# A change to a kernel

A Trainium2 kernel in raw Bass. Each change is traced through the code before it is run; then its result is given, and at the end why.

## The inputs

From the reference program:

~~~python
D_MODEL = 2048
BATCH = 1
SEQ = 256
DEPTH = 2
N_A = DEPTH // 2
N_B = DEPTH - N_A
A_QK_DIM = 128
A_V_DIM = 2 * A_QK_DIM
A_HEADS = D_MODEL // A_V_DIM
A_WIDTH = A_HEADS * A_V_DIM
B_HEAD_DIM = 128
B_HEADS = D_MODEL // B_HEAD_DIM
B_WIDTH = B_HEADS * B_HEAD_DIM
BLOCK = 128
NEG = -1e30
EPS = 1e-5
DN_ALPHA = (2.0 * DEPTH) ** 0.25
DN_BETA = (8.0 * DEPTH) ** -0.25
DEPTH_2 = 1
GRID_W = 64
CTX_LEN = 256
N_MIXERS = 2
S5_GROUP = 16
S5_GROUPS = D_MODEL // S5_GROUP
S5_STATE = 64
S5_DT_MIN = 0.001
S5_DT_MAX = 0.1
HG_HEADS = 16
HG_DK = D_MODEL // HG_HEADS
HG_DV = D_MODEL // HG_HEADS
HG_CHUNK = 32
MLP_HIDDEN = 4 * D_MODEL
NORM_EPS = 1e-6
_drawn_inputs = setup_inputs
def setup_inputs(seed=0):
    out = dict(first_inputs(seed))
    for name, value in second_inputs(seed + 1).items():
        if name != "x":
            out[name + "_2"] = value
    return out
def setup_inputs(seed=0):
    import zlib
    import numpy as np
    out = dict(_drawn_inputs(seed))
    spreads = {}
    factors = {'b_mod': 5.731,
     'a_lam_q1': 7.892,
     'a_lam_k1': 8.0,
     'a_lam_q2': 8.0,
     'a_lam_k2': 6.597,
     'a_subln_g': 25.873,
     'kv_b_mod': 8.0,
     'ctx_2': 83.456,
     'c_ctx_2': 158.848,
     'norm_mix_pre_2': 3.799,
     'norm_mix_post_2': 4.011,
     'norm_mlp_pre_2': 3.584,
     'norm_mlp_post_2': 4.133,
     's5_a_re_2': 200.0,
     's5_a_im_2': 3.732,
     's5_log_dt_2': 4.764,
     's5_b_re_2': 4.348,
     's5_b_im_2': 4.294,
     's5_c_re_2': 4.315,
     's5_c_im_2': 4.269}
    for name, (base, spread) in spreads.items():
        noise = np.random.default_rng([zlib.crc32(name.encode()), seed]).standard_normal(out[name].shape)
        drawn = base * np.exp(spread * noise) if base else spread * noise
        out[name] = __import__('jax').numpy.asarray(drawn.astype(out[name].dtype))
    for name, factor in factors.items():
        out[name] = (out[name] * factor).astype(out[name].dtype)
    return out
~~~

## The kernel

This version passes the check below. Parts that the changes do not touch are left out, as marked.

~~~python
import math
from contextlib import ExitStack
import concourse.bass as bass
from concourse import mybir
F32 = mybir.dt.float32
F32R = mybir.dt.float32r
ALU = mybir.AluOpType
ACT = mybir.ActivationFunctionType
AX = mybir.AxisListType.X
MUL, ADD, SUB, MAX, MIN = ALU.mult, ALU.add, ALU.subtract, ALU.max, ALU.min
D = 2048
KT = 16
ALPHA = 4.0 ** 0.25
LAM_INIT = 0.8 - 0.6 * math.exp(-0.3 * 0)
QK_SCALE = 128.0 ** -0.5
GELU_C = math.sqrt(2.0 / math.pi)
NSLOT = 6
SLOTF = 2048
DOUBLINGS = 10
GA, GD, GC, GM, GV = (0, 1, 2), (0, 1, 2, 3), (5, 6), (4,), (0, 1, 2, 3, 5, 6)
GL, GT, GO = (0, 1), (2, 3), (2, 3, 5, 6)
class Turns:
    def __init__(self):
        self.at, self.turn, self.had = {}, {}, {}
    def use(self, key, group, dmas=1):
        k = self.turn.get(group, 0)
        self.turn[group] = k + 1
        place = group[k % len(group)]
        self.had[place] = self.had.get(place, 0) + dmas
        self.at[key] = (place, self.had[place])
class Order:
    def __init__(self, sems):
        self.sems, self.n, self.own = sems, {}, None
    def up(self, name):
        self.n[name] = self.n.get(name, 0) + 1
        self.own = (self.sems[name], self.n[name])
        return self.sems[name], 1
MODS = ([("m0s", nt) for nt in range(0, 32, 4)] + [("m2a", nt) for nt in range(0, 32, 4)]
        + [("m0g", nt) for nt in range(32, 48, 4)] + [("m1s", nt) for nt in range(0, 32, 4)]
        + [("kv", nt) for nt in range(0, 32, 4)] + [("m1g", nt) for nt in range(32, 48, 4)]
        + [("m2b", nt) for nt in range(32, 64, 4)] + [("m2d", nt) for nt in range(64, 80, 4)]
        + [("m2c", nt) for nt in range(80, 96, 4)])
MOD_END = {g: max(j for j, (h, _) in enumerate(MODS) if h == g) for g, _ in MODS}
MOD_FIRST = {g: min(j for j, (h, _) in enumerate(MODS) if h == g) for g, _ in MODS}
MOD_GROUPS = sorted(MOD_END, key=MOD_END.get)
MOD_OFF = {"m2": 0, "m2x": 96, "m0": 128, "kv": 176, "m1": 208}
MOD_OF = {"m0s": "m0", "m0g": "m0", "m2a": "m2", "m2b": "m2", "m2d": "m2", "m2c": "m2", "m1s": "m1", "m1g": "m1", "kv": "kv"}
MOD_AT_PRE = {**{pn: 8 + pn for pn in range(8)}, 9: 16, 11: 17}
MOD_AT_BL = {0: 18, 9: 19, 10: 20, 19: 21, 20: 22}
MOD_AT_A = {8: 23}
# ... lines 51 to 57 stand in the diff
TILES_FIRST, TILES_B, TILE_M2A = 24, 36, 166
U_TILES = 8
G_TILES = {1 + 10 * p + s: (16 * (N_PRE + 1 + p) + 2 * s, 16 * (N_PRE + 1 + p) + 2 * s + 2) for p in range(3) for s in range(8)}
GATE_OUT = {9 + 10 * p: N_PRE + 1 + p for p in range(3)}
FRONT = [(kind, 0, p) for kind in ("wout0", "q", "g", "k", "v", "wout1") for p in range(4)]
GLU = [(kind, 0, p) for p in range(4) for kind in ("value", "gate")]
# ... lines 64 to 74 stand in the diff
OPERAND = {"pre": 0, N_Q: 1, N_K: 2, N_GLU: 3, N_MLP: 4}
def tiles_by(part):
    return TILES_B + -(-(16 * N_PRE - TILES_B) * part // 96)
KK_AFTER = [min(16 * N_PRE, tiles_by(6 * (ch + 1)) + 2) for ch in range(16)]
def mod_done(group):
    return MOD_GROUPS.index(group) + 1
def tables():
    ring, bank = Turns(), Turns()
    slots = tuple(range(NSLOT))
    def load(*key):
        for q in range(4):
            ring.use((*key, q), slots)
    def mod(j):
        load("mod", j)
        bank.use(("mod", j), GM)
    def step(n):
        for q in range(4):
            if (n, q) in DVE_PART:
                ring.use(("mod", *DVE_PART[n, q]), slots)
            ring.use(("step", n, q), slots)
            if n in MOD_IN:
                ring.use(("mod", MOD_IN[n], q), slots)
        for b in range(2):
            bank.use(("step", n, b), GD)
        if n in MOD_IN:
            bank.use(("mod", MOD_IN[n]), GM)
        if n in MOD_AT_STEP:
            mod(MOD_AT_STEP[n])
    def tile(i):
        pn, k = divmod(i, 16)
        if k == 0:
            for b in range(2):
                bank.use(("proj", pn, b), GD if pn < N_PRE else GL)
        if k % 4 == 0:
            ring.use(("proj", pn, k // 4), slots)
    for i in range(3):
        bank.use(("cols", i), GA)
    for j in range(8):
        mod(j)
        if j == 4:
            bank.use(("lam",), GA)
    for k in range(8):
        bank.use(("xt", 0, k), GV)
    for i in range(16 * N_PRE):
        pn, k = divmod(i, 16)
        tile(i)
        if pn == 1 and k < 8:
            for s in (2 * k, 2 * k + 1):
                bank.use(("st", "bc"[s // 8], s % 8), GC)
        for ch in range(16):
            if KK_AFTER[ch] == i + 1:
                bank.use(("kk", ch), GC)
        if k == 15 and pn in MOD_AT_PRE:
            mod(MOD_AT_PRE[pn])
    bank.use(("fu",), GC)
    for i in range(U_TILES):
        tile(16 * N_PRE + i)
    bank.use(("ss", 0), GC)
    for pc in range(8):
        tile(16 * N_PRE + U_TILES + pc)
        bank.use(("u", 0, pc), GC)
    for b in range(32):
        for r in range(2):
            bank.use(("bl", b, r), GC)
        for i in range(*G_TILES.get(b, (0, 0))):
            tile(i)
        if b:
            bank.use(("vc", b - 1), GT)
        if b in MOD_AT_BL:
            mod(MOD_AT_BL[b])
    bank.use(("vc", 31), GT)
    for t in range(21):
        if 0 <= t - 5 < 16:
            bank.use(("ao", t - 5), GC)
        if 0 <= t - 4 < 16:
            bank.use(("at", t - 4), GT)
        if t < 16:
            bank.use(("as", t), GL)
        if t in MOD_AT_A:
            mod(MOD_AT_A[t])
        if t >= 17:
            bank.use(("bc", "m0g", t - 17), GC)
    for layer in range(2):
        for k in range(8) if layer == 0 else (7,):
            bank.use(("oT", layer, k), (GO, GA)[layer])
        for n in (range(0, N_W1), range(N_W1, N_GLU))[layer]:
            if n in (N_Q, N_K):
                for k in range(8):
                    bank.use(("xt", STEPS[n][0], k), GA)
            if n == N_K:
# ... lines 165 to 173 left out
        for t in range(35):
# ... lines 175 to 180 left out
            if t in MOD_AT_B:
                mod(MOD_AT_B[t])
# ... lines 183 to 200 left out
    for n in range(N_GLU, NS):
# ... lines 202 to 205 left out
        if n == N_MLP - 1:
# ... lines 207 to 209 left out
def build(nc, A, out):
    ctx = ExitStack()
    with ctx:
        ring_t, bank_t = tables()
        names = ["rows", "x", "ctx", "hc", "kk", "lam", "sub", "b", "c", "ar", "ai", "dt", "ms0", "ms1", "cl0", "cl1", "toep", "out", "bcg", "bcb",
                 "zf", "x_out", "x_back", "te0", "te1", "te2", "te3", "st0", "st1", "st2", "p0", "p1", "p2", "p3", "x1",
                 "dve", "act", "pool",
                 "ident", "cin", "cexp", "cact", "dtexp", "lam_cols", "scol", "mod_sum", "mod_bias", "Bbar", "taken", "half",
# ... lines 218 to 221 left out
        S = {n: ctx.enter_context(nc.semaphore(n)) for n in names}
# ... lines 223 to 266 left out
        AH, AL, AW = (second.enter_context(nc.sbuf_tensor(n_, [128, 4096], F32R)) for n_ in ("att_hi", "att_lo", "att_w_hi"))
# ... lines 268 to 271 left out
        HH, HL, DH, DL = (sbr(n_, 4096) for n_ in ("in_hi", "in_lo", "hid_hi", "hid_lo"))
# ... lines 273 to 309 left out
        for name, src, n in vecs:
            col[name] = pos
            r = 0
            while r < n:
                tile, p0 = (pos + r) // 128, (pos + r) % 128
                m = min(n - r, 128 - p0)
                row_copies.append((reg(tile * 128, 128)[p0:p0 + m, :], src[r:r + m, :]))
# ... lines 317 to 322 left out
        for g2 in range(2):
            sd_dst = reg(tile * 128, 128)[p0:p0 + 16, :].rearrange("p (m g h) -> p m g h", m=4, g=2)
            row_copies.append((sd_dst[:, :, g2, :], sd_src[g2]))
# ... lines 326 to 336 left out
        def mod_acc(j):
            i = DVE_NO[j] % 2
# ... lines 339 to 464 left out
        exs = [sm[:, 1024 + 512 * j_:1536 + 512 * j_] for j_ in range(2)]
# ... lines 466 to 498 left out
        part_of = [key for key in ring_t.at if key[0] == "mod" and key[-1] < 3 and key[1] not in DVE_MOD]
        part_no = {key: i + 1 for i, key in enumerate(part_of)}
        def spent(key):
# ... lines 502 to 510 left out
            if key[1] in DVE_MOD:
                return S["dtaken"], 4 * DVE_NO[key[1]] + key[2] + 1
            return (S["taken"], part_no[key]) if key[-1] < 3 else filled(*key[:-1])
        def sync_program(sp):
            order = list(ring_t.at)
            held = {}
            def place(*key):
# ... lines 518 to 521 left out
                assert order.pop(0) == key
                return slot(*key), LANDED[i]
            def load(key, W, k0, n0, q):
                dst, sem = place(*key, q)
                if key[0] == "step" and N_GLU <= key[1] < N_MLP:
# ... lines 527 to 529 left out
            def load_w(key, W, k0, n0):
                for q in range(4):
                    if key[0] == "step" and (key[1], q) in DVE_PART:
                        j, c = DVE_PART[key[1], q]
# ... lines 534 to 552 left out
            for b in range(32):
                for i in range(*G_TILES.get(b, (0, 0))):
# ... lines 555 to 580 left out
            def step(n):
# ... lines 582 to 584 left out
                elif kind == "out":
# ... lines 586 to 588 left out
            for n in range(N_W1):
# ... lines 590 to 595 left out
            for t in range(35):
                if t in MOD_AT_B:
                    mod(MOD_AT_B[t])
            for n in range(N_W1, N_GLU):
                step(n)
                if n == N_W1:
# ... lines 602 to 656 left out
        def gpsimd_program(g):
# ... lines 658 to 664 left out
            def proj_out(pnl):
                buf, name, _ = stage(pnl)
# ... lines 667 to 734 left out
            for b in range(32):
                if b in (0, *GATE_OUT):
                    pn = GATE_OUT.get(b, N_PRE)
# ... lines 738 to 766 left out
        def scalar_program(a):
# ... lines 768 to 812 left out
            def round_of(n, last=False):
                for h in range(8 * n + 4, 8 * n + (8 if last else 12)):
                    if h == 8 * n + 11:
                        finish(n)
                        if n == N_MLP - 1:
# ... lines 818 to 827 left out
            def finish(n):
# ... lines 829 to 836 left out
                elif kind == "g":
# ... lines 838 to 842 left out
                elif kind == "k":
# ... lines 844 to 847 left out
                elif kind == "v":
# ... lines 849 to 853 left out
                elif kind == "value":
# ... lines 855 to 859 left out
                elif kind == "gate":
# ... lines 861 to 865 left out
                elif kind == "out" and gr == 0:
# ... lines 867 to 869 left out
                elif kind == "out" and gr == 3 and p:
                    mlp_squares(p - 1)
                elif kind == "in":
# ... lines 873 to 889 left out
            def mod(j):
                a.wait_ge(*filled("mod", j))
                if j:
                    a.wait_ge(S["mod_sum"], max(i for i in range(j) if i not in DVE_MOD) + 1)
# ... lines 894 to 908 left out
            def tile(i):
# ... lines 910 to 913 left out
                elif i >= 16 * N_PRE + NG:
                    a.wait_ge(*tile_done(i - NG))
                elif NT <= i < 16 * N_PRE:
# ... lines 917 to 990 left out
            for b in range(33):
# ... lines 992 to 1000 left out
                for i in range(*G_TILES.get(b + 1, (0, 0))):
# ... lines 1002 to 1034 left out
            for n in range(N_W1):
# ... lines 1036 to 1040 left out
                elif n == N_K:
                    a.preload_act_table_set(logs)
                    a.wait_ge(*filled("step", N_K - 1, 1))
# ... lines 1044 to 1048 left out
                round_of(n, n in (N_Q - 1, N_W1 - 1))
# ... lines 1050 to 1053 left out
            for t in range(35):
# ... lines 1055 to 1066 left out
                if t in MOD_AT_B:
                    mod(MOD_AT_B[t])
# ... lines 1069 to 1072 left out
                if t > 30:
                    w_hi(8 * N_W1 + t - 31)
            to_T(1, 7)
            for n in range(N_W1, N_GLU):
# ... lines 1077 to 1140 left out
            for n in range(N_GLU, N_MLP):
# ... lines 1142 to 1149 left out
            w_hi(8 * N_MLP + 3)
# ... lines 1151 to 1157 left out
            a.wait_ge(S["xn"], 2)
            split_in("mlp", raw, pcol, M("m2", 48), 4, HHk)
            for n in range(N_MLP, NS):
                round_of(n)
                if n in ROW_AT:
                    bcast("mlp", row_mlp)
            mlp_squares(3)
            rsqrt(st[:, 0:2], st[:, 2:4], st[:, 4:6], 8)
        def vector_program(v):
            o = Order(S)
            def tt(dst, x, y, op, *to):
                return v.tensor_tensor(dst, x, y, op).then_inc(*(to or o.up("dve")))
            def ts(dst, x, s1, s2, o1, o2, *to):
                if s2 is None:
                    return v.tensor_scalar(dst, x, s1, None, o1).then_inc(*(to or o.up("dve")))
                return v.tensor_scalar(dst, x, s1, s2, o1, o2).then_inc(*(to or o.up("dve")))
            def stt(dst, x, s1, y, o1, o2, *to):
                return v.scalar_tensor_tensor(out=dst, in0=x, scalar=s1, in1=y, op0=o1, op1=o2
                                              ).then_inc(*(to or o.up("dve")))
            def copy(dst, src, *to):
                return v.tensor_copy(dst, src).then_inc(*(to or o.up("dve")))
            def recip(dst, src, *to):
                return v.reciprocal(dst, src).then_inc(*(to or o.up("dve")))
            def empty(*key):
                o.own = emptied(*key)
                return o.own[0], 1
            def own():
                v.wait_ge(*o.own)
            def newton(dst, var, tmp, r, *to):
                v.wait_ge(S["rs0"], r + 1)
                tt(tmp, dst, dst, MUL)
                own()
                tt(tmp, tmp, var, MUL)
                own()
                ts(tmp, tmp, -0.5, 1.5, MUL, ADD)
                own()
                tt(dst, dst, tmp, MUL, *to)
            def turned_in(which, dst, acol_, bcol_):
                for k2 in range(0, 8, 2):
                    v.wait_ge(*filled("xt", which, k2))
                    if k2 == 0:
                        own()
                    for j in range(2):
                        k = 2 * k2 + j
                        ts(dst[:, k, :], bank("xt", which, k2)[:, 256 * j:256 * j + 256], acol_[:, k:k + 1], bcol_[:, k:k + 1],
                           MUL, ADD, *(empty("xt", which, k2) if j else o.up("dve")))
                    yield k2
            def to_T(layer, *part):
                for k2 in part or range(8):
                    v.wait_ge(S["oth"], 8 * layer + k2 + 1)
                    tt(ALk[:, 2 * k2:2 * k2 + 2, :], bank("oT", layer, k2)[:, :].rearrange("p (j n) -> p j n", j=2),
                       AHk[:, 2 * k2:2 * k2 + 2, :], SUB, *empty("oT", layer, k2))
            def w_lo(h):
                if h >= 8 * NS:
                    return
                v.wait_ge(S["whi"], h + 1)
                tt(lo_half(h), raw_half(h), whi(h), SUB, *o.up("wlo"))
            def in_lo(dst, hi_, src, q, n):
                v.wait_ge(S["hhi"], 4 * OPERAND[n] + q + 1)
                own()
                tt(quarter(dst, q), quarter(src, q), quarter(hi_, q), SUB, *o.up("hlo"))
            def split_in(which, raw_, acol_, bcol_, hi_, dst, n, first=8 * NS):
                for k2 in turned_in(which, raw_, acol_, bcol_):
                    if k2:
                        v.wait_ge(*emptied("xt", which, k2 - 1))
                        in_lo(dst, hi_, raw_, k2 // 2 - 1, n)
                        w_lo(first + k2 // 2 - 1)
                v.wait_ge(*emptied("xt", which, 7))
                in_lo(dst, hi_, raw_, 3, n)
                w_lo(first + 3)
            def round_of(n, last=False):
                for h in range(8 * n + 4, 8 * n + (8 if last else 12)):
                    if h == 8 * n + 8 and N_GLU + 2 < n < N_MLP and n % 2:
                        by_row(aN, (n - N_GLU) // 2 - 1, row_mix, "gsq", "mix")
                    if h == 8 * n + 11:
                        finish(n)
                        if n == N_MLP - 1:
                            continue
                    w_lo(h)
                    if n in (N_Q, N_Q + 1):
# ... lines 1238 to 1245 stand in the diff
                t2, c = i // 8, i // 2 % 4
                cs = slice(512 * c, 512 * c + 512)
                if i == 0:
                    v.wait_ge(S["bcg"], 16 * 2)
                    v.wait_ge(S["bcb"], 16)
                own()
                if i % 2 == 0:
                    tt(xv[:, t2, cs], xv[:, t2, cs], lnG0[c], MUL)
                else:
                    tt(xv[:, t2, cs], xv[:, t2, cs], lnB[:, cs], ADD, *o.up("ln" if c == 3 else "dve"))
            def by_row(dst, p, row, squared, spread_, js=range(2)):
                cs = slice(512 * p, 512 * p + 512)
                v.wait_ge(*emptied("bc", spread_, 3))
# ... lines 1259 to 1270 stand in the diff
                to = o.up("dtaken" if k % 4 == 3 else "dve")
                if k == 0:
                    ts(mod_acc(j), w_k, c_k, None, MUL, None, *to)
                else:
                    stt(mod_acc(j), w_k, c_k, mod_acc(j), MUL, ADD, *to)
            def finish(n):
                kind, gr, p = STEPS[n]
                cs = slice(512 * p, 512 * p + 512)
                bs_ = step_banks(n)
                if kind in ("wout0", "wout1"):
                    if p == 0:
                        v.wait_ge(*emptied("bc", "m0g" if n == 0 else "m1g", 3))
                        v.wait_ge(S["x1" if n == 0 else "x_back"], 16)
                    for j, b in enumerate(bs_):
                        v.wait_ge(*filled("step", n, j))
                        own()
                        tt(res_tmp, b, bcA[:, cs], MUL, *empty("step", n, j))
                        own()
                        stt(xv[:, j, cs], xv[:, j, cs], ALPHA, res_tmp, MUL, ADD)
                        own()
                        v.bn_stats(bs[:, j, p, :], xv[:, j, cs]).then_inc(*o.up("dve"))
                elif kind == "g":
                    for j, b in enumerate(bs_):
                        v.wait_ge(S["gsil"], 2 * p + j + 1)
                        tt(gN[1][:, j, cs], b, exb[j], MUL, *empty("step", n, j))
                elif kind == "gate":
                    for j in range(2):
                        v.wait_ge(*emptied("step", n, j))
                        own()
                        tt(aN[:, j, cs], aN[:, j, cs], exs[j], MUL, *o.up("gated"))
                elif kind == "out" and gr:
                    for j, b in enumerate(bs_):
                        v.wait_ge(*filled("step", n, j))
                        if gr == 1:
                            v.wait_ge(*emptied("step", n - 8, j))
                        own()
                        tt(yN[:, j, cs], b, yN[:, j, cs], ADD, *empty("step", n, j))
                    if gr == 3 and p:
                        by_row(yN, p - 1, row_mlp, "ysq", "mlp")
                elif kind == "in":
                    i = 2 * (4 * gr + p)
                    for j in range(2):
                        sq = SQ[:, 512 * j:512 * j + 512]
                        v.wait_ge(*emptied("step", n, j))
                        tt(sq, sq, sq, MUL, *o.up("relu2"))
                    for j in range(2):
                        k = 4 * p + 2 * j
                        v.wait_ge(S["hidhi"], i + j + 1)
                        own()
                        tt(DLk[:, k:k + 2, :], SQ[:, 512 * j:512 * j + 512].rearrange("p (k n) -> p k n", k=2), DHk[:, k:k + 2, :], SUB,
                           *o.up("hid"))
            def mod_bias(group):
                j = MOD_END[group]
                first_nt = MODS[MOD_FIRST[group]][1]
                bias, boff = MOD_BIAS[group]
                n = MODS[j][1] + 4 - first_nt
                base = MOD_OFF[MOD_OF[group]] + first_nt
                v.wait_ge(S["mod_sum"], j + 1)
                if group == "m2a":
                    pr = MB0[:, 256:320].rearrange("p (n v) -> p v n", v=2)
                    tt(MODC[:, 0:32], pr[:, 0, :], C(bias, 0, 32), ADD)
                    tt(MODC[:, 96:128], pr[:, 1, :], C(bias, 0, 32), ADD, *o.up("mod_bias"))
                else:
                    tt(MODC[:, base:base + n], MB0[:, base:base + n], C(bias, boff + first_nt, n), ADD, *o.up("mod_bias"))
            def project(pnl):
                if pnl < 24:
                    return
                buf, name, before = stage(pnl)
                key = ("proj", pnl // 2, pnl % 2)
                g2 = GXB[pnl % 2].rearrange("p (t n) -> p t n", t=2)
                v.wait_ge(S["gsig"], pnl - 23)
                tt(g2, g2, SUBG[:, :].unsqueeze(1).to_broadcast([128, 2, 256]), MUL)
                if before:
                    v.wait_ge(S[name], 16 * before)
                own()
                tt(buf, bank(*key)[:, :], GXB[pnl % 2], MUL, *empty(*key))
            for i in range(3):
                m = min(128, ncol - 128 * i)
                v.wait_ge(*filled("cols", i))
                copy(cols[:, 128 * i:128 * i + m], bank("cols", i)[:, 0:m], *empty("cols", i))
# ... lines 1351 to 1363 left out
            def discretise():
# ... lines 1365 to 1404 left out
                for _ in range(DOUBLINGS):
# ... lines 1406 to 1476 left out
            for _ in discretise():
# ... lines 1478 to 1633 left out
            def bl(b):
                if b > 1:
                    v.wait_ge(*filled("bl", b - 2, 1))
                for _ in cmul(Bb[:, 0], Bb[:, 1], L2v, 4, 8, 4 * b, *bls[b % 2], bt, False, "blm"):
# ... lines 1638 to 1693 left out
                    p, s_ = a_p(i), a_stat(i)
                    bv = bank("as", i)[:, :].rearrange("p (c s) -> p c s", c=2)[:, :, 0:w_]
                    v.wait_ge(*filled("as", i))
                    if i > 3:
                        v.wait_ge(*filled("at", i - 4))
                    if i > 5:
                        v.wait_ge(*emptied("ao", i - 6))
                    own()
                    stt(p, distm[:, t2, 0:w_].unsqueeze(1).to_broadcast([128, 2, w_]), -(2.0 ** (-(h + 1))), bv, MUL, ADD,
                        *empty("as", i))
                    own()
                    v.tensor_reduce(s_[:, 0:2], p, AX, MAX, negate=True).then_inc(*o.up("amax"))
                if t >= 17:
                    w_lo(t - 17)
            v.wait_ge(*emptied("ao", 15))
            ts(ssq_a, ssq_a, 1.0 / 256, 1e-5, MUL, ADD, *o.up("var"))
            rs = st[:, 192:208]
            newton(rs, ssq_a, st[:, 224:240], 1)
            v.wait_ge(S["p3"], 16)
            own()
            for h in range(9):
                for t2 in range(2 if h < 8 else 0):
                    oh = oN[0][:, t2, 256 * h:256 * h + 256]
                    stt(oh, oh, rs[:, 2 * h + t2:2 * h + t2 + 1], gN[0][:, t2, 256 * h:256 * h + 256], MUL, MUL,
                        *o.up("on" if t2 else "dve"))
                if h in (2, 4, 6):
                    to_T(0, h // 2 - 1)
            to_T(0, 3, 4, 5, 6, 7)
            def layer_norm(l):
                mv = st[:, 0:4].rearrange("p (t s) -> p t s", t=2)
                own()
                for t2 in range(2):
                    v.bn_aggr(mv[:, t2, :], bs[:, t2, :, :].rearrange("p c s -> p (c s)")).then_inc(*o.up("dve"))
                own()
                ts(st[:, 4:6], mv[:, :, 1], 1e-5, None, ADD, None, *o.up("var"))
                newton(st[:, 6:8], st[:, 4:6], st[:, 8:10], 2 + l)
                if l == 0:
                    own()
                    for t2 in range(2):
                        ts(xv[:, t2, :], xv[:, t2, :], mv[:, t2, 0:1], st[:, 6 + t2:7 + t2], SUB, MUL, *o.up("xhat"))
                    return
                v.wait_ge(S["bcg"], 16 * 3)
                v.wait_ge(S["bcb"], 16 * 2)
                for t2 in range(2):
                    for op, sc_, row in ((SUB, mv[:, t2, 0:1], lnG), (MUL, st[:, 6 + t2:7 + t2], lnB)):
                        own()
                        for hf in range(2):
                            cs = slice(1024 * hf, 1024 * hf + 1024)
                            stt(xv[:, t2, cs], xv[:, t2, cs], sc_, row[:, cs], op, MUL if op is SUB else ADD,
                                *o.up("ln" if hf and op is MUL else "dve"))
            v.memset(ones, 1.0).then_inc(*o.up("ones"))
            for n in range(N_W1):
                if n == N_Q:
                    layer_norm(0)
                    mod_bias("m1s")
                    own()
                    stt(sc1, M("m1", 16), 1.0, C("lng"), ADD, MUL)
                    stt(q_shift, M("m1", 16), 1.0, C("lnb"), ADD, MUL)
                    own()
                    tt(q_shift, q_shift, M("m1", 0), ADD, *o.up("scol"))
                    split_in("q", h_raw["q"], sc1, q_shift, AHk, ALk, N_Q, 8 * n)
                    scan_ctx(2)
                elif n == N_K:
                    v.wait_ge(*emptied("xt", "q", 7))
                    v.wait_ge(*filled("step", N_K - 1, 1))
                    own()
                    ts(sc1, M("kv", 16), 1.0, None, ADD, None, *o.up("scol"))
                    split_in("k", h_raw["k"], sc1, M("kv", 0), AHk, ALk, N_K)
                    v.wait_ge(*filled("zf"))
                    v.wait_ge(S["zf"], 32)
                    tt(zz, bank("zf")[:, 0:32].rearrange("p (t h) -> p t h", t=2), bf.unsqueeze(1).to_broadcast([128, 2, 16]), ADD,
                       *empty("zf"))
                    own()
                    ts(tz, zz, -1.0, None, MUL, None)
                    own()
                    tt(tz, tz, zz, MIN, *o.up("zt"))
                    ts(lf, zz, 0.0, None, MIN, None)
                    v.wait_ge(S["zl"], 1)
                    own()
                    tt(lf, lf, tz, SUB, *o.up("lf"))
                round_of(n, n in (N_Q - 1, N_W1 - 1))
                if n == N_K - 1:
                    mod_bias("kv")
                elif n == N_K + 6:
                    mod_bias("m1g")
            v.wait_ge(*filled("nFT"))
            ts(nFT[0:16, :], bank("nFT")[0:16, 0:256], -1.0, None, MUL, None, *empty("nFT"))
            v.wait_ge(*filled("FN"))
            copy(FN, bank("FN")[:, 0:32].rearrange("p (t h) -> p t h", t=2), *empty("FN"))
            for t in range(35):
                if 0 <= t - 3 < 32:
                    i = t - 3
                    h, t2 = i // 2, i % 2
                    s_ = stat2[:, 4 * (i % 4):4 * (i % 4) + 4]
                    cs = slice(128 * h, 128 * h + 128)
                    v.wait_ge(S["fexp"], i + 1)
                    recip(s_[:, 2:3], s_[:, 1:2])
                    v.wait_ge(*filled("fo", i))
                    own()
                    stt(oN[1][:, t2, cs], bank("fo", i)[:, 0:128], s_[:, 2:3], gN[1][:, t2, cs], MUL, MUL, *empty("fo", i))
                if 0 <= t - 1 < 32:
                    i = t - 1
                    h, t2 = i // 2, i % 2
                    w_ = 128 * (t2 + 1)
                    p, s_ = wk2[:, i % 4, 0:w_], stat2[:, 4 * (i % 4):4 * (i % 4) + 4]
                    v.wait_ge(*filled("fs", i))
                    if i > 3:
                        v.wait_ge(*filled("ft", i - 4))
                    own()
# ... lines 1803 to 1810 stand in the diff
                    w_lo(8 * N_W1 + t - 31)
            to_T(1, 7)
            v.tensor_reduce(of_row, ident[:, :].rearrange("p (c q) -> p q c", q=8), AX, ADD).then_inc(*o.up("dve"))
            v.memset(sm[:, 1168:1424], 0.0).then_inc(*o.up("dve"))
            own()
            for t2 in range(2):
                for a_ in range(4):
                    v.tensor_reduce(to_chunk[:, t2, a_, t2, :], ident[:, :].rearrange("p (c q) -> p c q", q=8), AX, ADD
                                    ).then_inc(*o.up("dve"))
            for n in range(N_W1, N_GLU):
                round_of(n, n == N_GLU - 1)
            layer_norm(1)
            v.wait_ge(S["mod_sum"], 48)
            v.wait_ge(S["sq"], 2)
            for t2 in range(2):
                ts(ss_rows[:, t2, :], of_row, ss_lat[:, t2:t2 + 1], None, MUL, None, *o.up("ss_rows"))
            u_norm(1)
            v.wait_ge(S["hc"], 16 * 8)
            turn(1)
            for pc in range(8):
                u_piece(1, pc)
            for f in range(2):
                copy(state(f, 0), halved(stA, f))
            for f in range(2):
                for k in range(31):
                    vk = VL[:, f, k].rearrange("p r (v d) -> p v r d", v=2)
                    own()
                    tt(halved(t_2, f), state(f, k)[:, :, ::-1], halved(LS8[:, :], f), MUL)
                    tt(halved(t_1, f), state(f, k), halved(LR8[:, :], f), MUL)
                    if k == 0:
                        v.wait_ge(*emptied("vl", f, 7))
                    own()
                    tt(halved(t_1, f), halved(t_1, f), vk, ADD)
                    own()
                    tt(state(f, k + 1), halved(t_1, f), halved(t_2, f), ADD, *o.up("step"))
            def gelu_cube(q):
                z, e_ = gelu_at(q)
                v.wait_ge(S["gq"], q + 1)
                ts(e_, e_, 0.044715, 1.0, MUL, ADD)
                own()
                tt(e_, e_, z, MUL, *o.up("gx"))
            def gelu_gate(q):
                z, e_ = gelu_at(q)
                v.wait_ge(S["gs"], q + 1)
                own()
                tt(z, z, e_, MUL, *o.up("gz"))
            for q in range(2):
                gelu_cube(q)
            for q in range(2):
                gelu_gate(q)
            for i in range(1, 4, 2):
                v.wait_ge(*filled("y", 1, i))
                copy(y_place(1, i), y_bank(1, i), *empty("y", 1, i))
                if i == 1:
                    for q in range(2):
                        in_lo(HLk, HHk, zT, q, N_GLU)
                    for h in range(8 * N_GLU, 8 * N_GLU + 4):
                        w_lo(h)
            for k in range(4, 8, 2):
                v.wait_ge(*filled("z", k))
                for g2 in range(2):
                    copy(z_place(k, g2), z_bank(k, g2), *(empty("z", k) if g2 else o.up("dve")))
            for q in range(2, 4):
                gelu_cube(q)
            for q in range(2, 4):
                gelu_gate(q)
                in_lo(HLk, HHk, zT, q, N_GLU)
            mod_bias("m2b")
            own()
            tt(pcol, M("m2", 32), C("npost"), MUL, *o.up("pcol"))
            for n in range(N_GLU, N_MLP):
                round_of(n)
            def row_factors(dst, row, squared, spread_, r):
                by_row(dst, 3, row, squared, spread_, (0,))
                v.wait_ge(S[squared], 8)
                v.reduce_sum(st[:, 2:4], ssq_g.rearrange("p (t n) -> p t n", t=2), AX).then_inc(*o.up("dve"))
                own()
                ts(st[:, 2:4], st[:, 2:4], 1.0 / D, 1e-6, MUL, ADD, *o.up("var"))
                by_row(dst, 3, row, squared, spread_, (1,))
                newton(st[:, 0:2], st[:, 2:4], st[:, 4:6], r)
                own()
            def add_scaled(src, i):
                t2, cs = row_halves[i]
                stt(xv[:, t2, cs], src[:, t2, cs], st[:, t2:t2 + 1], xv[:, t2, cs], MUL, ADD, *o.up("xres"))
            def x_factor(t2):
                newton(st[:, 12 + t2:13 + t2], st[:, 2 + t2:3 + t2], st[:, 4 + t2:5 + t2], 6 + t2)
                own()
                ts(diag[t2], ident[:, :], st[:, 12 + t2:13 + t2], None, MUL, None, *o.up("xn"))
            def x_var(t2):
                v.wait_ge(S["xsq"], 2 * t2 + 2)
                ts(st[:, 2 + t2:3 + t2], ssq_x[:, 2 * t2:2 * t2 + 1], ssq_x[:, 2 * t2 + 1:2 * t2 + 2], 1.0 / D, ADD, MUL)
                own()
                ts(st[:, 2 + t2:3 + t2], st[:, 2 + t2:3 + t2], 1e-6, None, ADD, None, *o.up("var"))
            row_factors(aN, row_mix, "gsq", "mix", 5)
            for i in range(4):
# ... lines 1906 to 1912 stand in the diff
            stt(pcol, M("m2", 64), 1.0, C("mpre"), ADD, MUL, *o.up("scol"))
            x_var(1)
            x_factor(1)
            split_in("mlp", raw, pcol, M("m2", 48), HHk, HLk, N_MLP)
            for n in range(N_MLP, NS):
                round_of(n)
                if n == max(SUMS_AT) + 1:
                    mod_bias("m2c")
                    own()
                    tt(pcol2, M("m2", 80), C("mpost"), MUL, *o.up("pcol"))
            row_factors(yN, row_mlp, "ysq", "mlp", 8)
            for i in range(4):
                add_scaled(yN, i)
        def tensor_program(p):
            def mm(dst, l_, r_, start, stop):
                return p.matmul(dst, l_, r_, start=start, stop=stop, skip_group_check=True)
            def tr(dst, src, k=128):
                return p.transpose(dst, src, ident[0:k, 0:k])
            said = {}
            def room(*key):
                i = bank_t.at[key][0]
                if i in said:
                    p.wait_ge(*emptied(*said[i]))
                said[i] = key
            def sums(j):
                group, nt = MODS[j]
                if j in DVE_MOD:
                    p.wait_ge(S["dtaken"], 4 * DVE_NO[j] + 4)
                    p.wait_ge(S["ones"], 1)
                else:
                    p.wait_ge(*emptied("mod", j))
                ended = sum(1 for g_ in MOD_GROUPS if MOD_END[g_] < j)
                if j == MOD_FIRST[group] and ended:
                    p.wait_ge(S["mod_bias"], ended)
                c_ = mod_c(j)
                for i in range(4):
                    c0 = 256 + 2 * (nt + i) if group == "m2a" else mod_base(j) + i
                    rows, by = (mod_acc(j), ones) if j in DVE_MOD else (ROWS, sel[:, c_])
                    t = mm(MB0[:, c0:c0 + c_.stop - c_.start], rows[:, 128 * i:128 * i + 128], by, True, True)
                t.then_inc(S["mod_sum"], 1)
            def mod(j):
                if j and j - 1 != MOD_END["m0s"] and j - 1 not in SUMS_AT.values():
                    sums(j - 1)
                for q in range(4):
                    mod_part(j, q)
            def mod_part(j, q):
                w = chunk("mod", j, q)
                p.wait_ge(*landed("mod", j, q))
                if q == 0:
                    room("mod", j)
                for i in range(4):
                    t = mm(bank("mod", j)[32 * i:32 * i + 32, :], cwide[:, 4 * q + i, :], w[:, i, :], q == 0, q == 3)
                t.then_inc(*(fill("mod", j) if q == 3 else (S["taken"], 1)))
            def turn_scaled():
                for k2 in range(8):
                    key = ("xt", "mlp", k2)
                    room(*key)
                    for t2 in range(2):
                        if k2 == 0:
                            p.wait_ge(S["xn"], t2 + 1)
                        for j in range(2):
                            k = 2 * k2 + j
                            t = mm(bank(*key)[:, 256 * j + 128 * t2:256 * j + 128 * t2 + 128], xv[:, t2, 128 * k:128 * k + 128],
                                   diag[t2], True, True)
                    t.then_inc(*fill(*key))
            def turn_in(which, src, part=range(8)):
                for k2 in part:
                    key = ("xt", which, k2)
                    room(*key)
                    for j in range(2):
                        for t2 in range(2):
                            k = 2 * k2 + j
                            t = tr(bank(*key)[:, 256 * j + 128 * t2:256 * j + 128 * t2 + 128],
                                   src[:, t2, 128 * k:128 * k + 128])
                    t.then_inc(*fill(*key))
            def to_T(layer, *part):
                for k2 in part or range(8):
                    key = ("oT", layer, k2)
                    if layer == 0:
                        p.wait_ge(S["on"], k2 + 1)
# ... lines 1993 to 2007 left out
            def multiply(n):
                kind, gr, pn = STEPS[n]
                a_hi, a_lo = (AHk, ALk) if n < N_GLU else (DHk, DLk) if kind == "out" else (HHk, HLk)
                if n in MOD_IN and MOD_IN[n] - 1 not in SUMS_AT.values():
# ... lines 2012 to 2014 left out
                for r in range(8):
# ... lines 2016 to 2021 left out
                    elif n == 0:
                        p.wait_ge(*emptied("oT", 0, r))
                    elif n == N_W1 and r % 2 == 0:
                        p.wait_ge(*emptied("oT", 1, r + 1))
                    elif n in OPERAND and r % 2 == 0:
# ... lines 2027 to 2176 left out
            for b in range(33):
# ... lines 2178 to 2184 left out
                for i in range(*G_TILES.get(b, (0, 0))):
# ... lines 2186 to 2226 left out
            for n in range(N_W1):
# ... lines 2228 to 2232 left out
                elif n == N_K:
# ... lines 2234 to 2245 left out
                if n in SUMS_AT:
                    sums(SUMS_AT[n])
# ... lines 2248 to 2260 left out
            for t_ in range(35):
# ... lines 2262 to 2277 left out
                if t_ < 32:
# ... lines 2279 to 2281 left out
                    if t_ == 0:
                        p.wait_ge(*emptied("step", N_W1 - 1, 1))
# ... lines 2284 to 2287 left out
                if t_ in MOD_AT_B:
                    mod(MOD_AT_B[t_])
# ... lines 2290 to 2297 left out
            for n in range(N_W1, N_GLU):
                multiply(n)
                if n in SUMS_AT:
                    sums(SUMS_AT[n])
# ... lines 2302 to 2342 left out
            for n in range(N_GLU, N_MLP):
                multiply(n)
                if n in SUMS_AT:
                    sums(SUMS_AT[n])
# ... lines 2347 to 2350 left out
            for n in range(N_MLP, NS):
                multiply(n)
                if n in SUMS_AT:
                    sums(SUMS_AT[n])
# ... lines 2355 to 2359 left out
        def _(e):
            sync_program(e)
        @block.gpsimd
        def _(e):
            gpsimd_program(e)
        @block.scalar
        def _(e):
            scalar_program(e)
        @block.vector
        def _(e):
            vector_program(e)
        @block.tensor
        def _(e):
# ... lines 2373 to 2392 left out
~~~

## The check

Each version is built for the chip and then run in the instruction-level simulator with its race detector on. The run must end, and the outputs must be finite and agree with the reference within bounds. A version can fail by a data race, a semaphore race, a deadlock, NaN or inf, wrong values, a read of memory that it has not written, or a refusal by the build. The simulator fills memory that was never written with NaN and refuses most reads of bytes that still belong to an earlier tile. The race detector takes semaphore waits and drains, with what follows from them, as order. Queue order serves between TensorE's matmuls and transposes, except in the row-tile case below; on another engine it does not order a compute instruction's write after an earlier compute instruction's read, whatever the distance. It also counts as data races, when nothing orders them, two engines on one PSUM bank and 32-partition quadrant, reads included; two matmuls from different row tiles of one tiling mode into one bank and quadrant; and two Pool instructions in which different Q7 cores both read or both write the same 16 partitions, the cores being counted from each operand's start partition. A wait on an engine's compute instruction covers its earlier compute instructions. Most reads of SBUF or PSUM bytes last written under another tensor's name are refused, padding included.

## Change 1, to the kernel above

~~~diff
--- before.py
+++ after.py
@@ -51,7 +51,7 @@
 MOD_IN = {n: 24 + n for n in range(4)}
 MOD_AT_STEP = {n: 25 + n for n in range(4, 12)}
 MOD_AT_LN = (28,)
-MOD_AT_B = {5 + 5 * i: 41 + i for i in range(6)}
+MOD_AT_B = {5 + 10 * i: 43 + i for i in range(3)}
 TURN_AT_B = {4 * k + 8: k for k in range(7)}
 GATE_AT = {18 + 4 * q: q for q in range(4)}
 N_PRE, NT, NG = 12, 5, 4
@@ -64,11 +64,19 @@
 MLP = [(kind, g, p) for g in range(4) for kind in ("in", "out") for p in range(4)]
 STEPS = FRONT + GLU + MLP
 N_Q, N_K, N_W1, N_GLU, N_MLP, NS = 4, 12, 20, len(FRONT), len(FRONT) + len(GLU), len(STEPS)
-DVE_MOD = {37: 12, 38: 14, 39: 16, 40: 18, 47: 20, 48: 24, 49: 26, 50: 28, 51: 30, 52: 40, 53: 42, 54: 44, 55: 46}
+DVE_RUNS = [(12, 60, range(37, 43)), (20, 28, range(46, 48)), *((n, 16, (j,)) for n, j in
+            ((24, 48), (26, 49), (28, 50), (30, 51), (40, 52), (42, 53), (44, 54), (46, 55)))]
+PIECES, DVE_PART = {}, {}
+for n_, halves_, mods_ in DVE_RUNS:
+    for i_ in range(halves_):
+        for p_ in range(16 * len(mods_) * i_ // halves_, 16 * len(mods_) * (i_ + 1) // halves_):
+            PIECES.setdefault(8 * n_ + 4 + i_, []).append((mods_[p_ // 16], p_ % 16))
+            if p_ % 4 == 0:
+                DVE_PART[n_ + (i_ + 4) // 8, (i_ + 4) % 8 // 2] = mods_[p_ // 16], p_ % 16 // 4
+DVE_MOD = [j_ for _, _, mods_ in DVE_RUNS for j_ in mods_]
 DVE_NO = {j: i for i, j in enumerate(DVE_MOD)}
-SUMS_AT = {11: 35, 12: 36, 14: 37, 16: 38, 18: 39, 20: 46, 22: 47, 26: 48, 28: 49, 30: 50, 31: 51, 42: 52, 44: 53, 46: 54, 48: 55}
-DVE_PART = {(n + (c + 1) // 2, 2 - c % 2 * 2): (j, c) for j, n in DVE_MOD.items() for c in range(4)}
-DVE_PART[N_W1 - 1, 3] = DVE_PART.pop((N_W1, 0))
+SUMS_AT = {11: 35, 12: 36, 13: 37, 14: 38, 16: 39, 17: 40, 18: 41, 19: 42, 20: 45, 22: 46, 23: 47, 26: 48, 28: 49, 30: 50, 31: 51,
+           42: 52, 44: 53, 46: 54, 48: 55}
 ROW_AT = {N_GLU: "mix", NS - 6: "mlp"}
 TURNED = ("q", "k", "in")
 TURNS_AT = ((0, 1, 2), (3,), (4, 5), (6,), (7,), (), (), ())
@@ -1238,8 +1246,8 @@
                         ln_piece(8 * (n - N_Q) + h - 8 * n - 4)
                     if n < 8 and h % 2:
                         scan_ctx(1)
-                    if n - n % 2 in DVE_MOD.values():
-                        mod_piece(n, h - 8 * n - 4)
+                    for j, k in PIECES.get(h, ()):
+                        mod_piece(j, k)
                 if last:
                     finish(n)
             def ln_piece(i):
@@ -1259,12 +1267,10 @@
                 for j in js:
                     v.wait_ge(S[squared], 2 * p + j + 1)
                     tt(dst[:, j, cs], dst[:, j, cs], row[:, cs], MUL)
-            def mod_piece(n, s):
-                j = next(j_ for j_, n_ in DVE_MOD.items() if n_ == n - n % 2)
-                k = 8 * (n % 2) + s
+            def mod_piece(j, k):
                 c_k, w_k = cwide[:, k, mod_c(j)], chunk("mod", j, k // 4)[:, k % 4, :]
                 if k == 0 and DVE_NO[j] > 1:
-                    v.wait_ge(S["mod_sum"], list(DVE_MOD)[DVE_NO[j] - 2] + 1)
+                    v.wait_ge(S["mod_sum"], DVE_MOD[DVE_NO[j] - 2] + 1)
                 if k % 4 == 0:
                     v.wait_ge(*landed("mod", j, k // 4))
                 own()
@@ -1803,8 +1809,6 @@
                     stt(p, bank("fs", i)[:, 0:w_], FN[:, t2, h:h + 1], negm[:, t2, 0:w_], ADD, ADD, *empty("fs", i))
                     own()
                     v.tensor_reduce(s_[:, 0:1], p, AX, MAX, negate=True).then_inc(*o.up("fmax"))
-                if t < 4:
-                    mod_piece(N_W1 - 1, 4 + t)
                 if t - 1 in TURN_AT_B:
                     to_T(1, TURN_AT_B[t - 1])
                 if t > 30:
@@ -1906,7 +1910,8 @@
                 add_scaled(aN, i)
             x_var(0)
             w_lo(8 * N_MLP + 3)
-            mod_piece(N_MLP - 1, 7)
+            for j, k in PIECES[8 * N_MLP + 3]:
+                mod_piece(j, k)
             x_factor(0)
             mod_bias("m2d")
             own()
~~~

### Trace

1. The hunks in order.
 - `MOD_AT_B` shrinks from mods 41–46 to `{5: 43, 15: 44, 25: 45}`. This touches ring slots and PSUM bank 4 (`GM`).
 - `DVE_RUNS`, `PIECES`, `DVE_PART`, `DVE_MOD` and `SUMS_AT` are rebuilt. VectorE now takes mods 37–42 over 60 halves and 46–47 over 28. This touches the ring order, `mod_acc`, `dtaken` and `mod_sum`.
 - `round_of` on VectorE takes its pieces from `PIECES.get(h, ())`.
 - `mod_piece(j, k)` takes explicit arguments, and its `mod_sum` wait indexes a list.
 - The `t < 4` pieces in phase B go away.
 - The call after `w_lo(8 * N_MLP + 3)` reads `PIECES[259]`.

2. Constants: `N_Q`=4, `N_K`=12, `N_W1`=20, `N_GLU`=24, `N_MLP`=32, `NS`=64. In MODS, m0s is 0–7, m2a 8–15, m0g 16–19, m1s 20–27, kv 28–35, m1g 36–39, m2b 40–47, m2d 48–51 and m2c 52–55.

3. Are all halves visited? Run (12, 60) gives h = 100..159. `round_of(n)` covers 8n+4..8n+11, and with `last` it stops at 8n+7. Rounds 12–18 cover 100–155 and round 19 covers 156–159. Run (20, 28) gives 164..191; rounds 20–22 cover 164–187 and round 23 covers 188–191. Run (30, 16) ends at h = 259, which the loop skips by `continue`. The separate call takes it with `PIECES[259] = [(51, 15)]`, the piece that the old `mod_piece(31, 7)` made. Nothing is lost by removing the `t < 4` block.

4. Can two parts claim one `DVE_PART` key? In the first run a pair of halves spans 3.2 pieces, so 3 or 4 consecutive p, which hold at most one multiple of 4. First trip: i=0,1 gives p 0–2, key (12, 2), value (37, 0). Last: p=92 falls at i=58 (floor 92.8 = 92), key (19, 3). In the second run p=28 falls at i=25, key (23, 2). The 16-half runs give (n,2), (n+1,0), (n+1,2), (n+2,0), the same keys as the old formula. No key collides.

5. Does `dtaken` keep its meaning? `spent` returns `4 * DVE_NO[key[1]] + key[2] + 1`. Pieces run in order of j and k through `DVE_MOD` = 37..42, 46, 47, 48..55, with one increment at each k%4 == 3. The counts agree.

6. Are the sums on TensorE still in order? After multiply: 36 at step 12, 37 at 13, 38 at 14, 39 at 16, 40 at 17, 41 at 18, 42 at 19. Then `mod(43)` skips sum 42 because it is in `SUMS_AT.values()`, `mod(44)` does 43 and `mod(45)` does 44. Step 20 does 45, step 22 does 46 and step 23 does 47. Sum j therefore brings `mod_sum` to j+1.

7. Can each sum get its pieces? `sums(j)` waits `dtaken >= 4 * DVE_NO[j] + 4`. Mod 37 ends at p=15, i=9, h=109, a half of step 13. Mod 38 ends at h=119 (step 14), 39 at 129 (step 16), 40 at 139 (step 17), 41 at 149 (step 18) and 42 at 159 (step 19). Mod 46 ends at 177 (step 22) and 47 at 191 (step 23). Each last half belongs to the step whose multiply precedes the sum, so this wait alone asks nothing ahead of the step.

8. Accumulator reuse: the wait is `mod_sum >= DVE_MOD[DVE_NO[j] - 2] + 1` at k=0.
 - Mod 39 starts at p=32, i=20, h=120 and needs 38, from sum 37 after step 13.
 - Mod 40 starts at h=130 and needs 39, from sum 38 after step 14.
 - Mod 41 starts at h=140 and needs 40, from sum 39 after step 16.
 - Mod 42 starts at p=80, i=50, h=150, inside round 18 (148–155). It needs `DVE_MOD[3] + 1` = 41, from sum 40 after step 17.

 The address body of `mod_acc` is left out, so its aliasing is not judged.

9. Does sum 40 have another gate? In `sums`: `if j == MOD_FIRST[group] and ended: p.wait_ge(S["mod_bias"], ended)`. Mod 40 is the first of m2b. `ended` counts the groups whose `MOD_END` is under 40: m0s 7, m2a 15, m0g 19, m1s 27, kv 35, m1g 39. That makes 6, so TensorE waits `mod_bias >= 6` after multiply(17).

10. Who gives the sixth `mod_bias`? Each `mod_bias(group)` call raises the semaphore once, and `mod_done(group)` numbers m1g as 6. On VectorE, m1s is handled at n=4, kv after `round_of(11)`, and m1g by `elif n == N_K + 6: mod_bias("m1g")`, which stands after `round_of(18)`. The diff leaves that line alone.

11. Can VectorE get through round 18 first? VectorE's `finish` has no branch for "v", so that is not what would hold it. But h=150 lies in this round, and `for j, k in PIECES.get(h, ())` reaches `mod_piece(42, 0)`. That instruction stream waits `mod_sum >= 41`. Only `sums(40)` raises the value to 41, and TensorE holds that behind `mod_bias >= 6`. The wait sits before the m1g call in VectorE's own stream.

12. The cycle: TensorE in `sums(40)`, with `mod_sum` at 40, waits for `mod_bias` 6. VectorE at h=150, with `mod_bias` at 5, waits for `mod_sum` 41. Both values come only from the other stream past its wait. In the version before, sum 40 ran inside `mod(41)` at t=5 of phase B, long after the m1g bias, so the gate was already open.

13. Could an extra increment of `mod_bias` open it? The early calls for m0s, m2a and m0g stand in lines left out. But `sums(36)` at step 12 expects 5 with kv just done, and `mod_done` counts one per group, so the printed numbering leaves no spare sixth.

14. Later gates, briefly. `sums(48)` at step 26 waits `mod_bias >= 7`; `mod_bias("m2b")` runs on VectorE before round 24, and it needs `mod_sum` 48 from sum 47 at step 23. That gate is consistent. Operands of `mod_piece` keep their shapes and memories.

15. Weighing: the part tables, `dtaken` numbering and piece coverage close. The closed cycle between steps 9 and 11 depends on no timing and rests on printed waits. Hidden accumulator aliasing could at most add a possible fault. The forecast is that the run stops with TensorE in `sums(40)` and VectorE at h=150 waiting for each other.

Verdict before the run: it deadlocks (chance of passing: 3 in 100).

### Result

The version deadlocked.

~~~text
DeadlockException: Deadlock detected!
simulate(): machine quiescent with 24 timeline(s) still parked — deadlock:
  Core 0: PE waits for DVE, DVE waits for ACT, ACT waits for PE.
  Core 0: PE is stuck at I-18733 (Matmult, kernel.py:1933): mod_bias (Sem146) is 5 and must be >= 6. DVE I-8008 (TensorTensor, kernel.py:1177) would add 1, but comes 25 instructions after I-7961, where DVE is stuck; 3 more instructions would add to it.
  Core 0: DVE is stuck at I-7961 (TensorTensor, kernel.py:1177): whi (Sem191) is 148 and must be >= 149. ACT I-3496 (TensorCopy, kernel.py:820) would add 1, but ACT is stuck at it; 363 more instructions would add to it.
  Core 0: ACT is stuck at I-3496 (TensorCopy, kernel.py:820): half (Sem149) is 1
~~~

## Trying a fix

PE sits in `sums(40)` after step 17: mod 40 opens m2b, six groups ended before it, and `mod_bias` is 5. The sixth is `mod_bias("m1g")`, which VectorE issues only after `round_of(18)`. DVE is stuck earlier in that round than step 11 put it, at `w_lo(148)`, waiting for `whi` 149; ACT owes that and waits on `half`, likely for PE's step 18 (the message is cut there). The entry `17: 40` in `SUMS_AT` set this off. The bias must come before round 18. Its own need, `mod_sum` 40, is met by sum 39 after step 16, so it can follow round 17. Moving sum 40 to step 18 instead would leave `mod_piece(42, 0)` at h=150 waiting for it. The later group gates, at mods 48 and 52, show no such slip.

~~~diff
--- before.py
+++ after.py
@@ -1781,5 +1781,5 @@
                 if n == N_K - 1:
                     mod_bias("kv")
-                elif n == N_K + 6:
+                elif n == N_K + 5:
                     mod_bias("m1g")
             v.wait_ge(*filled("nFT"))
~~~

The failed run had DVE past round 17 with PE already held in `sums(40)`, so a bias placed there opens the gate; h=150 then finds `mod_sum` 41. The bias still reads `MB0` between sums 39 and 40, guarded on both sides. What remains is hidden by the early stop: mod 47 now uses the second accumulator in rounds 22 and 23, whose address is left out, and the new ring order through phase B. A pass is likelier than not. Chance of passing: 82 in 100.

The patched version passed the check.

The run confirms that the earlier call opens the gate; the patched version was not run on a chip. The patch cures the fault, keeps all of the change and adds no wait; any point from the supply of `mod_sum` 40 to `w_lo(148)` would serve. The link from `half` to step 18 was a guess at left-out lines. "mod 47 now uses the second accumulator in rounds 22 and 23" leaves out a round: mod 47 starts at h = 178, in round 21.

## Why change 1 failed

The rule that decides comes from the code: a count that `sums` waits for and VectorE raises must be raised before any wait in VectorE's stream that TensorE can satisfy only after that sum. Before the change, sum 40 ran inside `mod(41)` in phase B, behind the m1g call.

A chip would hang too: the waits are the program's own, and the Trainium skill's page on debugging hangs names an unsatisfiable set of semaphore waits as a cause.

The trace in hindsight. The forecast of a deadlock was right. Steps 9 and 10 decided it: `mod_bias` needed at 6, and the sixth call after `round_of(18)`.

Steps 12 and 15 misplace VectorE. "VectorE at h=150, with `mod_bias` at 5, waits for `mod_sum` 41" is false: it stood at h = 148, waiting for `whi`, with ScalarE as a third party. The `mod_sum >= 41` wait of `mod_piece(42, 0)` lies two halves later and would also have closed a cycle, but was not reached. Step 11 rests on the same wait and overlooks `w_lo` before it.

The result settles step 13: no spare increment existed. The `mod_acc` aliasing left open in step 8 raised nothing in the patched version.

To carry over. When a change moves a TensorE sum earlier among the steps, check every wait inside it, such as the `mod_bias` count at a group's first mod, against where the other engine's stream raises it. That increment must not stand behind any wait that can be met only after TensorE has gone past that sum. Having halves of the next step in the round does not by itself close a cycle: round 17 ended with halves 144 to 147 of step 18, since `whi` stood at 148.
